# Transformer block step: attention, spatial gating, output projection and routed experts

A Trainium2 kernel in Tile, and a series of changes to it. Each change is traced through the code, then its result is given.

The kernel carries 512 prompt tokens and 64 sample tokens through modulated normalisation, input projection, attention, gating, output projection and a routed expert stage. In the middle phase `in_turn` interleaves the generators `sample_chain`, `prompt_chain`, `decode_all` and `bulk`, and keys of `done` such as `"decoded"`, `"last"` and `"sampled"` say when a generator may go on. Many SBUF tiles come from rings with a fixed number of slots, and in the middle phase PSUM banks come in the kinds `acc`, `w`, `s` and `x`. `route` marks the chosen experts in `M` and `E`; `order_experts` then forms prefixes over token tiles in `cum`, in the tile order 4, 0, 1, 2, 3, and `positions` turns `M` and `cum` into pair positions with three matmuls. Recorded tile accesses give the semaphores that order engines and DMAs.

## The inputs

The reference program's inputs, by name, type and shape:

~~~text
x_prompt: float32 [1, 512, 1024]
x_sample: float32 [8, 8, 1024]
c_prompt: float32 [1, 1024]
c_sample: float32 [8, 1024]
cache_k: float32 [80, 1, 128, 4, 128]
cache_v: float32 [80, 1, 128, 4, 128]
page_table: int32 [8, 8]
w_ada: float32 [1, 1024, 6144]
b_ada: float32 [1, 6144]
w_in: float32 [1, 1024, 2560]
w_o: float32 [1, 1024, 1024]
lam_q1: float32 [1, 64]
lam_k1: float32 [1, 64]
lam_q2: float32 [1, 64]
lam_k2: float32 [1, 64]
g_subln: float32 [1, 128]
rel_bias: float32 [32, 4]
g_sg_ln: float32 [1, 4, 128]
b_sg_ln: float32 [1, 4, 128]
w_s: float32 [1, 4, 128, 128]
b_s: float32 [1, 4, 128]
w_rg: float32 [1, 1024, 4]
b_rg: float32 [1, 4]
w_re: float32 [1, 1024, 16]
b_re: float32 [1, 16]
w_gate: float32 [1, 16, 1024, 512]
w_up: float32 [1, 16, 1024, 512]
w_down: float32 [1, 16, 512, 1024]
g_final: float32 [1024]
~~~

## The kernel

This version passes the check below. Parts that the changes do not touch are left out, as marked.

~~~python
import math
from contextlib import ExitStack
import numpy as np
import concourse.bass as bass
import concourse.tile as tile
from concourse import mybir
from concourse._compat import with_exitstack
F32 = mybir.dt.float32
F32R = mybir.dt.float32r
I32 = mybir.dt.int32
AF = mybir.ActivationFunctionType
ALU = mybir.AluOpType
AX = mybir.AxisListType
PSUM = bass.MemoryType.PSUM
DRAM = bass.MemoryType.DRAM
D = 1024
NTOK = 576
EPS = 1e-6
LAM_INIT = 0.8 - 0.6 * math.exp(-0.3 * 0)
NEG = -1e30
WLEN = 1160
W0P = 776
NBIG = 4
NSMALL = 9
NSTAT = 2 * NBIG + NSMALL
NOVER = 24
NJOB = NSTAT + NOVER
AHEAD = 10
HURRY = 4
MAX_EXACT = 16
def _bucket(n):
    n = np.maximum(n, 0)
    nf = np.maximum(n, 1).astype(np.float32)
    large = MAX_EXACT + (np.log(nf / np.float32(MAX_EXACT)) / np.float32(np.log(128 / MAX_EXACT))
                         * np.float32(32 - MAX_EXACT)).astype(np.int32)
    large = np.minimum(large, 31)
    return np.where(n < MAX_EXACT, n, large)
class _Cols:
    def __init__(self):
        self.parts = []
        self.at = {}
        self.n = 0
    def add(self, name, a):
        a = np.asarray(a, np.float32)
        full = np.zeros((128, a.shape[1]), np.float32)
        full[:a.shape[0]] = a
        self.at[name] = (self.n, self.n + a.shape[1], a.shape[0])
        self.parts.append(full)
        self.n += a.shape[1]
def _constants():
    c, d = _Cols(), _Cols()
    i = np.arange(128)
    c.add("ident", np.eye(128))
    c.add("before", i[:, None] < i[None, :])
# ... lines 55 to 64 left out
    c.add("hmask", hm)
    st = np.zeros((128, 9))
    for g in range(4):
        st[32 * g + np.arange(9), np.arange(9)] = 1
    st[127, :] = 1
    c.add("selt", st)
    c.add("selb", st[:, np.append(1 + np.arange(64) // 8, 0)])
    sg = np.zeros((128, 20))
    sg[i[i % 32 < 20], i[i % 32 < 20] % 32] = 1
    c.add("selg", sg)
    c.add("iota_r", np.tile(i, (128, 1)))
    c.add("iota_j", np.tile(np.arange(NOVER), (128, 1)))
    row = 128 * np.arange(5)[None] + i[:, None]
    c.add("pair", np.concatenate([row + 1, row + NTOK + 1], 1))
    c.add("trash", i[:, None] + 2 * NTOK + 1)
    c.add("pid2", 2 * i[:, None] + np.arange(2)[None])
    c.add("iota_e", np.tile(np.arange(16), (128, 1)))
    c.add("rev_e", np.tile(15 - np.arange(16), (128, 1)))
    c.add("pri", np.tile(4 - np.arange(4), (128, 1)))
# ... lines 84 to 94 left out
    d.add("rep", np.tile(np.eye(8), (1, 8)))
# ... lines 96 to 104 left out
_AT, _AT_START, _CONST, _START = _constants()
@with_exitstack
def step_kernel(ctx, tc, a, dbg=None):
# ... lines 108 to 112 left out
    V, A, G, S = nc.vector, nc.scalar, nc.gpsimd, nc.sync
    keep = tc.keep_in_program_order
    def pool(name, bufs=1, stack=ctx, **kw):
        return stack.enter_context(tc.tile_pool(name=name, bufs=bufs, **kw))
# ... lines 117 to 120 left out
    def ring(p, n, tag):
        return lambda name, dt=F32: p.tile([128, n], dt, tag=tag, name=name)
# ... lines 123 to 131 left out
    def tiny(shape, name, dt=F32, bufs=4):
        return small_tiles.tile(shape, dt, name=name, bufs=bufs)
    kinds = {}
    def open_banks(**n):
        banks.close()
        kinds.clear()
        for kind, bufs in n.items():
            kinds[kind] = pool("p" + kind, bufs, banks, space=PSUM, reuse_waits="tile")
    def bank(kind, name="bank"):
        kind = kind if kind in kinds else "w"
        return kinds[kind].tile([128, 512], F32, tag=kind, name=name)
    open_banks(acc=4, w=4)
    def rows_of(row, n, parts=128):
        return bass.AP(tensor=row.tensor, offset=row.offset, ap=[[0, parts], [1, n]])
    blob = con.tile([128, _CONST.shape[1]], F32, name="blob")
    startt = vslot("startt")
    def C(name):
        table, at = (startt, _AT_START) if name in _AT_START else (blob, _AT)
        lo, hi, rows = at[name]
        return table[:rows, lo:hi]
# ... lines 152 to 160 left out
    class T:
        matmul = staticmethod(lambda *a, **kw: on_pe(nc.tensor.matmul, *a, **kw))
        transpose = staticmethod(lambda *a, **kw: on_pe(nc.tensor.transpose, *a, **kw))
    def arrival(us):
        nonlocal loaded
        loaded = max(loaded, clock) + us
        return loaded + 2.0
    def in_turn(*streams):
        nonlocal clock
        live = [[g, 0.0] for g in streams]
        while live:
# ... lines 172 to 177 left out
            try:
                wait = next(live[n][0])
                live[n][1] = clock + wait if isinstance(wait, (int, float)) else wait
            except StopIteration:
                del live[n]
# ... lines 183 to 187 left out
    for t in range(4):
        xin.append(wpage("x"))
        S.dma_start(xin[t], x_prompt[0, t * 128:(t + 1) * 128])
    xs = page("xs")[:64]
    S.dma_start(xs, x_sample.rearrange("b q d -> (b q) d"))
    ms0 = vslot("ms0")
    for j in range(2):
        A.dma_start(ms0[127:128, :].rearrange("p (q j f) -> p j q f", q=4, j=2)[:, j],
                    b_ada[0:1, j * 1024:(j + 1) * 1024].rearrange("p (q f) -> p q f", q=4))
    ident, ones = C("ident"), C("ones")
    mhalf = con.tile([128, 8], F32, name="mhalf")
    G.memset(mhalf, -0.5)
    def rsqrt(src, parts, n, scale):
        t = tiny([128, 8], "rsq")
        V.tensor_scalar(t[:parts, :n], src, scale, EPS, op0=ALU.mult, op1=ALU.add)
        r = tiny([128, 8], "rsr")
        G.tensor_tensor(r[:parts, :n], t[:parts, :n], mhalf[:parts, :n], op=ALU.pow)
        return r[:parts, :n]
    def split(raw, h, l):
        A.copy(h, raw)
        return V.tensor_tensor(l, raw, h, op=ALU.subtract)
    pc = bank("w")
    for k in range(8):
        T.transpose(pc[:, k * 9:(k + 1) * 9], crow[:, k * 128:(k + 1) * 128], ident[:9, :9])
    cT = ph.tile([128, 8, 32], F32, name="cT")
    V.memset(cT, 0.0)
    ce = tiny([128, 72], "ce", bufs=1)
    A.activation(ce, pc[:, :72], AF.Exp, scale=-1.0)
    V.tensor_scalar(ce, ce, 1.0, None, op0=ALU.add)
# ... lines 217 to 219 left out
    def ada_rows(banks_, tile_of):
        for k0 in (0, 4):
            ws = [tile_of(k) for k in range(k0, k0 + 4)]
            for cc, pm in enumerate(banks_):
                for g in range(4):
                    T.matmul(pm[32 * g:32 * g + 32, :], cT[:, k0 + g, :], ws[g][:, cc * 512:(cc + 1) * 512],
                             start=(k0 == 0), stop=(k0 > 0))
    modd = dram.tile([4, 65, 1024], F32, name="modd")
    def ada_rest(j):
        ws = [vslot("wada") for _ in range(4)]
        for k in range(8):
            S.dma_start(ws[k // 2][:, (k % 2) * 1024:(k % 2 + 1) * 1024],
                        w_ada[0, k * 128:(k + 1) * 128, (j + 2) * 1024:(j + 3) * 1024])
        tile_of = lambda k: ws[k // 2][:, (k % 2) * 1024:(k % 2 + 1) * 1024]
        ms, mr = page("modsb"), page("modr")
        pms = [bank("acc"), bank("acc")]
        ada_rows(pms, tile_of)
        S.dma_start(ms[127:128, :], b_ada[0:1, (j + 2) * 1024:(j + 3) * 1024])
        for cc in range(2):
            (A.copy if cc else V.tensor_copy)(ms[:127, cc * 512:(cc + 1) * 512], pms[cc][:127, :])
        if j < 3:
            pt = bank("w")
            for k in range(8):
                T.matmul(pt[:, 16 * k:16 * k + 9], ms[:, k * 128:(k + 1) * 128], C("selt"), start=True, stop=True)
            V.tensor_scalar(modT[:, j], pt[:, :128].rearrange("p (k r) -> p k r", k=8)[:, :, 0],
                            1.0 if j == 2 else 0.0, None, op0=ALU.add)
        for cc in range(2):
            pm = bank("w")
            T.matmul(pm[:65], C("selb"), ms[:, cc * 512:(cc + 1) * 512], start=True, stop=True)
            dst = mr[:65, cc * 512:(cc + 1) * 512]
            if j == 2:
                V.tensor_scalar(dst, pm[:65], 1.0, None, op0=ALU.add)
            else:
                V.tensor_copy(dst, pm[:65])
        S.dma_start(modd[j], mr[:65])
    MOD = {"g1": 0, "sh2": 1, "sc2": 2, "g2": 3}
    def load_mod(m, nm, sample):
        S.dma_start(m, modd[MOD[nm], :64, :] if sample else rows_of(modd[MOD[nm], 64:65, :], 1024))
        return m
    xT = [vslot("xT"), vslot("xT")]
    for t in range(4):
        sq = page("sq")
        ss = tiny([128, 1], "ss")
        A.activation(sq, xin[t], AF.Square, accum_out=ss)
        V.tensor_scalar(xin[t], xin[t], rsqrt(ss, 128, 1, 1.0 / D), None, op0=ALU.mult)
        for k2 in range(2):
            pb = bank("w")
            for k in range(4):
                T.transpose(pb[:, k * 128:(k + 1) * 128], xin[t][:, (4 * k2 + k) * 128:(4 * k2 + k + 1) * 128], ident)
            (A.copy if k2 else V.tensor_copy)(
                xT[k2].rearrange("p (k t) -> p k t", k=4)[:, :, t * 128:(t + 1) * 128],
                pb.rearrange("p (k t) -> p k t", k=4))
    sq = page("sq")
    ss = tiny([128, 1], "ss")
    A.activation(sq[:64], xs, AF.Square, accum_out=ss[:64])
    V.tensor_scalar(xs, xs, rsqrt(ss[:64], 64, 1, 1.0 / D), None, op0=ALU.mult)
    pxs = bank("w")
    for k in range(8):
        T.transpose(pxs[:, k * 64:(k + 1) * 64], xs[:, k * 128:(k + 1) * 128], ident[:64, :64])
    h1s = half("h1s").rearrange("p (k b q) -> p k b q", k=8, b=8)
    V.tensor_copy(h1s, pxs.rearrange("p (k b q) -> p k b q", k=8, b=8))
    shT = ph.tile([128, 8, 9], F32, name="shT")
    scT = ph.tile([128, 8, 9], F32, name="scT")
    hs = ph.tile([128, 8, 128], F32R, name="hs")
# ... lines 284 to 319 left out
    def mm3(out, x, w, first, last):
        T.matmul(out, x[0], w[0], start=first, stop=False)
        T.matmul(out, x[0], w[1], start=False, stop=False)
        T.matmul(out, x[1], w[0], start=False, stop=last)
    def mm2(out, x, w, first, last):
        T.matmul(out, x, w[0], start=first, stop=False)
        T.matmul(out, x, w[1], start=False, stop=last)
    qTs = ph.tile([128, 4, 64], F32, name="qTs")
    kTs = ph.tile([128, 4, 64], F32, name="kTs")
    vsm = [x.tile([64, 512], F32, name="vsm") for x in (pd, ph)]
    mgs = mid.tile([64, 1024], F32, name="mgs")
    modT = mid.tile([128, 3, 8], F32, name="modT")
    def load_win(c, k2):
        raw = wpage("win")
        S.dma_start(raw.rearrange("p (k f) -> p k f", k=2),
                    w_in[0, k2 * 256:(k2 + 1) * 256, c * 512:(c + 1) * 512].rearrange("(k p) f -> p k f", p=128))
        return raw
    def z_steps(c, done, sample, load, ahead=None):
        acc = [bank("acc") for _ in range(4)]
        sb = bank("x")
        ws = {}
        def prepare(k2):
            if k2 < 4:
                raw = load(c, k2)
                wh, wl = wpage("winh", F32R), wpage("winl", F32R)
                split(raw, wh, wl)
                ws[k2] = [[x[:, k * 512:(k + 1) * 512] for x in (wh, wl)] for k in range(2)]
# ... lines 347 to 394 left out
    def attention_tables():
# ... lines 396 to 409 left out
        bw = dram.tile([4, WLEN], F32, name="bw")
# ... lines 411 to 444 left out
    lam = ph.tile([128, 1], F32, name="lam")
    nlam = ph.tile([128, 1], F32, name="nlam")
    cfac = pd.tile([128, 1], F32, name="cfac")
    biasP = ph.tile([128, 4, 256], F32, name="biasP")
    far = ph.tile([128, 4], F32, name="far")
    biasD = pd.tile([128, 1024], F32, name="biasD")
    snew = pd.tile([128, 8, 64], F32, name="snew")
    junk = mid.tile([128, 128], F32, name="junk")
    gsub = mid.tile([128, 128], F32, name="gsub")
    kvi = pd.tile([128, 8, 4], I32, name="kvi")
# ... lines 455 to 463 left out
    def gather(t, view, idx):
        G.indirect_dma_start(out=t, out_offset=None, in_=view,
                             in_offset=bass.IndirectOffsetOnAxis(ap=idx, axis=0))
        return t
# ... lines 468 to 470 left out
    qbd = pd.tile([128, 8, 4, 32], F32, name="qbd")
    mxn = pd.tile([128, 8], F32, name="mxn")
# ... lines 473 to 491 left out
    def decode_all():
        kr, vr = ([[None] * 4 for _ in range(8)] for _ in range(2))
        def fetch(t, slot, view, b, ns):
            if b < 8:
                for n in ns:
                    t[b][n] = gather(slot("kvraw"), view, kvi[:, b, n:n + 1])
                    done["kv", b, n, view is cv] = arrival(1.46)
        def scores(b, hf, P):
            yield ("kv", b, 2 * hf + 1, False)
            sp = bank("s")
            for pair in range(2):
                kts = []
                for h in (2 * pair, 2 * pair + 1):
                    pk = bank("w")
                    for j in range(4):
                        T.transpose(pk[:, j * 128:(j + 1) * 128],
                                    kr[b][2 * hf + j // 2][:, (j % 2) * 512 + h * 128:(j % 2) * 512 + (h + 1) * 128], ident)
                    kts.append(half("ktr"))
                    (V.tensor_copy if h % 2 else A.copy)(kts[-1], pk)
                yield 1.1
                for h in (2 * pair, 2 * pair + 1):
                    T.matmul(sp[32 * h:32 * h + 32, :], qbd[:, b, h, :], kts[h % 2], start=True, stop=True)
                yield 0.0
            V.tensor_tensor(P[:, hf * 512:(hf + 1) * 512], sp, biasD[:, hf * 512:(hf + 1) * 512], op=ALU.add)
            fetch(kr, kslot, ck, b + 1, (2 * hf, 2 * hf + 1))
            if hf == 0:
                fetch(vr, vslot, cv, b + 1, (0, 1))
        def softmax(b, P):
            Pn = tiny([128, 64], "Pn", bufs=2)
            mx = tiny([128, 1], "mxd")
            V.reduce_max(mx, P, axis=AX.X)
            V.tensor_scalar(mx, mx, mxn[:, b:b + 1], -1.0, op0=ALU.max, op1=ALU.mult)
            sm = tiny([128, 2], "smd")
            A.activation(P, P, AF.Exp, bias=mx, accum_out=sm[:, 0:1])
            A.activation(Pn, snew[:, b, :], AF.Exp, bias=mx, accum_out=sm[:, 1:2])
            st = tiny([128, 1], "std")
            V.tensor_tensor(st, sm[:, 0:1], sm[:, 1:2], op=ALU.add)
            V.reciprocal(st, st)
            cb = tiny([128, 32], "cbd", bufs=2)
            V.tensor_scalar(cb, C("cmask"), st, cfac, op0=ALU.mult, op1=ALU.mult)
            done["P", b] = clock + 5.5
            return P, Pn, cb
        def values(b, P, Pn, cb):
            yield ("P", b)
            pa = bank("s")
            for j in range(8):
                T.matmul(pa[:, j * 32:(j + 1) * 32], P[:, j * 128:(j + 1) * 128], cb, start=True, stop=True)
            T.matmul(pa[:64, 256:288], Pn, cb, start=True, stop=True)
            aT = half("aTd")
            A.copy(aT[:, :256], pa[:, :256])
            V.tensor_copy(aT[:64, 256:288], pa[:64, 256:288])
            yield 0.9
            yield ("kv", b, 3, True)
            po = bank("s")
            for j in range(8):
                g = j % 4
                T.matmul(po[32 * g:32 * g + 32, :], aT[:, j * 32:(j + 1) * 32],
                         vr[b][j // 2][:, (j % 2) * 512:(j % 2 + 1) * 512], start=(j < 4), stop=(j >= 4 and g > 0))
            T.matmul(po[0:32, :], aT[:64, 256:288], vsm[0], start=False, stop=True)
            om = half("omd")
            V.tensor_tensor(om.rearrange("p (h d) -> p h d", h=4), po.rearrange("p (h d) -> p h d", h=4),
                            C("hmask")[:, :, None].to_broadcast([128, 4, 128]), op=ALU.mult)
            fetch(vr, vslot, cv, b + 1, (2, 3))
            yield 1.2
            pq = bank("s")
            T.matmul(pq[:64, :], C("selo")[:, 56 - 8 * b:120 - 8 * b], om, start=True, stop=True)
            if b == 0:
                V.tensor_copy(oacc, pq[:64, :])
            else:
                V.tensor_tensor(oacc, pq[:64, :], oacc, op=ALU.add)
        fetch(kr, kslot, ck, 0, range(4))
        fetch(vr, vslot, cv, 0, range(4))
        before = None
        for b in range(8):
            P = page("Pd")
            yield from scores(b, 0, P)
            if before:
                yield from values(b - 1, *before)
            yield from scores(b, 1, P)
            before = softmax(b, P)
        for k in range(8):
            load_wo(k, kslot if k < 4 else vslot)
        yield from values(7, *before)
        done["decoded"] = clock + 1.0
    def subln(o, p):
        b3 = [p, 4, 128]
        o3 = o.rearrange("p (h d) -> p h d", h=4)
        va = tiny([128, 4], "va")
        for h in range(4):
            A.activation(junk[:p], o3[:, h, :], AF.Square, accum_out=va[:p, h:h + 1])
        rs = rsqrt(va[:p], p, 4, 1.0 / 128)
        V.tensor_tensor(o3, o3, rs[:, :, None].to_broadcast(b3), op=ALU.mult)
        V.tensor_tensor(o3, o3, gsub[:p, None, :].to_broadcast(b3), op=ALU.mult)
    def prompt_scores(h, i, qT, kT):
        n = (i + 1) * 128
        near = min(n, 256)
        P = page("Pp").rearrange("p (m k) -> p m k", m=2)
        outs = [bank("w")[:, :n] for m in range(2)]
        for m in range(2):
            r = slice(64 * m, 64 * m + 64)
            T.matmul(outs[m], qT[r, i * 128:(i + 1) * 128], kT[r, :n], start=True, stop=True)
        for m in range(2):
            V.tensor_tensor(P[:, m, n - near:n], outs[m][:, n - near:n], biasP[:, h, 256 - near:], op=ALU.add)
# ... lines 595 to 619 left out
    gln = ph.tile([128, 512], F32, name="gln")
    bln = ph.tile([128, 512], F32, name="bln")
    wsT = ph.tile([128, 4, 128], F32, name="wsT")
    bsT = ph.tile([128, 4], F32, name="bsT")
    sgr = ph.tile([64, 36], F32, name="sgr")
    bd = ph.tile([64, 4, 8, 8], F32, name="bd")
# ... lines 626 to 678 left out
    wr = mid.tile([128, 8, 20], F32, name="wr")
    br = mid.tile([128, 20], F32, name="br")
    wk = mid.tile([128, 8, 32], F32, name="wk")
    V.memset(wk[:, :, 20:32], 0.0)
    lg0 = mid.tile([128, 20], F32, name="lg0")
    L = mid.tile([128, 5, 20], F32, name="L")
    h2d = dram.tile([NTOK, 1024], F32, name="h2d")
    x1d = dram.tile([NTOK, 1024], F32, name="x1d")
    def rows_at(o):
        return slice(128 * o, min(128 * o + 128, NTOK)), (128 if o < 4 else 64)
    def x_rows(o):
        return x_sample.rearrange("b q d -> (b q) d") if o == 4 else x_prompt[0, o * 128:(o + 1) * 128]
    def router_tables():
# ... lines 692 to 696 left out
        V.tensor_copy(wr[:, :, 4:20], we0)
        S.dma_start(br[:, 0:4], rows_of(b_rg, 4))
        S.dma_start(br[:, 4:20], rows_of(b_re, 16))
        S.dma_start(wk[:, :, 0:4], w_rg[0].rearrange("(k p) g -> p k g", p=128))
        S.dma_start(wk[:, :, 4:20], w_re[0].rearrange("(k p) g -> p k g", p=128))
    def load_x(o, x):
        S.dma_start(x[:rows_at(o)[1]], x_rows(o))
        return x
    def mix_transposed(mg, m):
        for x in m:
            x.append(pslot("m", F32R))
        for k in range(4):
            pm = bank("acc")
            for t in range(4):
                T.transpose(pm[:, t * 128:(t + 1) * 128], mg[:, t, k * 128:(k + 1) * 128], ident)
            split(pm, *(x[-1][:, k * 512:(k + 1) * 512] for x in m))
            yield 0.0
    def out_weights(j):
        raw, wh, wl = wpage("wo"), wpage("woh", F32R), wpage("wol", F32R)
        S.dma_start(raw.rearrange("p (k f) -> p k f", k=8), w_o[0, :, j * 128:(j + 1) * 128].rearrange("(k p) f -> p k f", p=128))
        keep(split(raw, wh, wl))
        return wh, wl
    def out_cols(j, w, m, xs_, zT):
        px, pz = bank("acc"), bank("acc")
        for t in range(4):
            T.transpose(px[:, t * 128:(t + 1) * 128], xs_[t][:, j * 128:(j + 1) * 128], ident)
        for k in range(8):
            o = slice((k % 4) * 512, (k % 4 + 1) * 512)
            wk = [x[:, k * 128:(k + 1) * 128] for x in w]
            T.matmul(pz, wk[0], m[0][k // 4][:, o], start=(k == 0), stop=False)
            T.matmul(pz, wk[0], m[1][k // 4][:, o], start=False, stop=False)
            T.matmul(pz, wk[1], m[0][k // 4][:, o], start=False, stop=(k == 7))
            yield 0.0
        z = zT[j // 4][:, (j % 4) * 512:(j % 4 + 1) * 512]
        A.activation(z, pz, AF.Copy, scale=modT[:, 0, j:j + 1])
        V.tensor_tensor(z, z, px, op=ALU.add)
    def router_prompt():
        pl = bank("w")
        for k in range(8):
            T.matmul(pl[:, :20], modT[:, 1, k:k + 1].to_broadcast([128, 128]), wk[:, k, :20], start=(k == 0), stop=(k == 7))
        V.tensor_tensor(lg0, pl[:, :20], br, op=ALU.add)
        V.tensor_tensor(wk, wk, modT[:, 2, :, None].to_broadcast([128, 8, 32]), op=ALU.mult)
    def second_prompt(k2, xs_, zT, ss, sc2):
        cs = slice(k2 * 512, (k2 + 1) * 512)
        sq = half("sq2")
        pms = []
        def keep_rows(pm, o):
            x1 = half("x1")
            A.copy(x1, pm)
            S.dma_start(x1d[rows_at(o)[0], cs], x1)
        for o in range(4):
            pm = bank("acc")
            for k in range(4):
                T.transpose(pm[:, k * 128:(k + 1) * 128], zT[k2][:, k * 512 + o * 128:k * 512 + (o + 1) * 128], ident)
            keep(V.tensor_tensor(xs_[o][:, cs], pm, sc2[:, cs], op=ALU.mult))
            A.activation(sq, pm, AF.Square, accum_out=ss[:, o, k2:k2 + 1])
            pms.append(pm)
            if not k2:
                keep_rows(pms.pop(), o)
            yield 0.0
        pl = bank("s")
        for k in range(4):
            T.matmul(pl[32 * k:32 * k + 32, :], wk[:, 4 * k2 + k, :], zT[k2][:, k * 512:(k + 1) * 512],
                     start=True, stop=True)
        if k2:
            V.tensor_tensor(lgT[0], pl, lgT[0], op=ALU.add)
        else:
            lgT.append(half("lgT"))
            V.tensor_copy(lgT[0], pl)
        for o, pm in enumerate(pms):
            keep_rows(pm, o)
    def logits_prompt(ss):
        sr = tiny([128, 4], "ssr", bufs=1)
        V.tensor_tensor(sr, ss[:, :, 0], ss[:, :, 1], op=ALU.add)
        r = rsqrt(sr, 128, 4, 1.0 / D)
        pl = bank("x")
        for o in range(4):
            T.matmul(pl[:, 20 * o:20 * o + 20], lgT[0][:, o * 128:(o + 1) * 128], C("selg"), start=True, stop=True)
        s4 = [128, 4, 20]
        lg = L[:, 0:4, :]
        V.tensor_tensor(lg, pl[:, :80].rearrange("p (t e) -> p t e", t=4), r[:, :, None].to_broadcast(s4), op=ALU.mult)
        V.tensor_tensor(lg, lg, lg0[:, None, :].to_broadcast(s4), op=ALU.add)
        return r
    def norm_prompt(o, x, r, sh2):
        hp = wpage("h2p")
        A.mul(x, x, r[:, o:o + 1])
        G.tensor_tensor(hp.rearrange("t (k d) -> t d k", k=8), x.rearrange("t (d k) -> t d k", k=8),
                        sh2.rearrange("t (d k) -> t d k", k=8), op=ALU.add)
        S.dma_start(h2d[rows_at(o)[0], :], hp)
    def second_sample(wo, x, g1, sc2, sh2):
        mT = half("msT")
        load_x(4, x)
        pm = bank("w")
        for k in range(8):
            T.transpose(pm[:, k * 64:(k + 1) * 64], mgs[:, k * 128:(k + 1) * 128], ident[:64, :64])
        A.copy(mT, pm)
        yield 1.0
        yield ("wo", 7)
        pz = bank("w")
        for k in range(8):
            for cc in range(2):
                T.matmul(pz[64 * cc:64 * cc + 64, :], mT[:, k * 64:(k + 1) * 64], wo[k][:, cc * 512:(cc + 1) * 512],
                         start=(k == 0), stop=(k == 7))
        yield 0.6
        hi = half("zhi")
        A.copy(hi[:64], pz[64:128, :])
        for cc, z in enumerate((pz[:64], hi[:64])):
            cs = slice(cc * 512, (cc + 1) * 512)
            tm = half("gm")
            keep(V.tensor_tensor(tm[:64], z, g1[:, cs], op=ALU.mult))
            V.tensor_tensor(x[:64, cs], x[:64, cs], tm[:64], op=ALU.add)
        rows, p = rows_at(4)
        S.dma_start(x1d[rows, :], x[:p])
        h2, hp = page("h2"), page("h2p")
        s2 = tiny([128, 1], "ss2")
        A.activation(h2[:p], x[:p], AF.Square, accum_out=s2[:p])
        r = rsqrt(s2[:p], p, 1, 1.0 / D)
        V.scalar_tensor_tensor(h2[:p], x[:p], r, sc2[:p], op0=ALU.mult, op1=ALU.mult)
        V.tensor_tensor(hp[:p].rearrange("t (k d) -> t d k", k=8), h2[:p].rearrange("t (d k) -> t d k", k=8),
                        sh2[:p].rearrange("t (d k) -> t d k", k=8), op=ALU.add)
        S.dma_start(h2d[rows, :], hp[:p])
        yield 8.5
        hT = h2.rearrange("p (k t) -> p k t", k=8)
        for k2 in range(2):
            pm = bank("w")
            for k in range(4):
                kk = k2 * 4 + k
                T.transpose(pm[:, k * p:(k + 1) * p], hp[:p, kk * 128:(kk + 1) * 128], ident[:p, :p])
            A.copy(hT[:, k2 * 4:k2 * 4 + 4, :p], pm[:, :4 * p].rearrange("p (k t) -> p k t", k=4))
        yield 1.2
        pl = bank("x")
        for k in range(8):
            T.matmul(pl[:p, :20], hT[:, k, :p], wr[:, k, :], start=(k == 0), stop=(k == 7))
        V.tensor_tensor(L[:p, 4, :], pl[:p, :20], br[:p], op=ALU.add)
    M = mid.tile([128, 5, 16], F32, name="M")
    V.memset(M, 0.0)
    cum = mid.tile([128, 6, 16], F32, name="cum")
    V.memset(cum[:, 4, :], 0.0)
    E = mid.tile([128, 2, 5, 16], F32, name="E")
    V.memset(E[64:128, :, 4, :], 0.0)
    wts = con.tile([128, 5, 2], F32, name="wts")
    def route(P, t0, n):
        ts_ = slice(t0, t0 + n)
        lg = L[:P, ts_].rearrange("p t (r e) -> p t r e", e=4)
        def tl(shape, name):
            return tiny([128, 5] + shape, name, bufs=1)[:P, ts_]
        def first_max(v, rows, name):
            b4 = [P, n, rows, 4]
            m, mm, eq = tl([rows], name + "m"), tl([rows], name + "x"), tl([rows, 4], name + "e")
            V.reduce_max(m, v, axis=AX.X)
            V.tensor_tensor(eq, v, m[:, :, :, None].to_broadcast(b4), op=ALU.is_equal)
            V.tensor_tensor(eq, eq, C("pri")[:P, None, None, :].to_broadcast(b4), op=ALU.mult)
            V.reduce_max(mm, eq, axis=AX.X)
            V.tensor_tensor(eq, eq, mm[:, :, :, None].to_broadcast(b4), op=ALU.is_equal)
            return m, eq
        m1, o1 = first_max(lg, 5, "r1")
        og = o1[:, :, 0, :]
        le2 = tl([4, 4], "le2")
        V.scalar_tensor_tensor(le2, o1[:, :, 1:5, :], NEG, lg[:, :, 1:5, :], op0=ALU.mult, op1=ALU.add)
        m2, o2 = first_max(le2, 4, "r2")
        sh = [P, n, 4, 4]
        for j, o in ((0, o1[:, :, 1:5, :]), (1, o2)):
            V.tensor_tensor(E[:P, j, ts_, :].rearrange("p t (g e) -> p t g e", g=4),
                            og[:, :, :, None].to_broadcast(sh), o, op=ALU.mult)
        V.tensor_tensor(M[:P, ts_, :], E[:P, 0, ts_, :], E[:P, 1, ts_, :], op=ALU.add)
        d = tl([4], "rd")
        V.tensor_tensor(d, lg[:, :, 0, :], m1[:, :, 0:1].to_broadcast([P, n, 4]), op=ALU.subtract)
        A.activation(d, d, AF.Exp)
        gp = tl([], "gp")
        V.reduce_sum(gp, d, axis=AX.X)
        V.reciprocal(gp, gp)
        d2, e2 = tl([4], "rd2"), tl([], "e2")
        V.tensor_tensor(d2, m2, m1[:, :, 1:5], op=ALU.subtract)
        V.tensor_tensor(d2, d2, og, op=ALU.mult)
        V.reduce_sum(e2, d2, axis=AX.X)
        A.activation(e2, e2, AF.Exp)
        rr = tl([], "rr")
        V.tensor_scalar(rr, e2, 1.0, None, op0=ALU.add)
        V.reciprocal(rr, rr)
        V.tensor_tensor(wts[:P, ts_, 0], rr, gp, op=ALU.mult)
        V.tensor_tensor(wts[:P, ts_, 1], wts[:P, ts_, 0], e2, op=ALU.mult)
    s16 = [128, 16, 16]
    def st(shape, name, dt=F32):
        return mid.tile(shape, dt, name=name)
    work16 = mid.tile(s16, F32, name="work16")
    rank, base, cap = (st([128, 16], n) for n in ("rank", "base", "cap"))
    idxw = con.tile([128, 16, 2], I32, name="idxw")
    idxo = con.tile([128, NOVER, 2], I32, name="idxo")
    toti = con.tile([128, 1], I32, name="toti")
    NCOL = (NSTAT, NOVER)
    idxt, idxd = ([con.tile([128, n], I32, name=f"{x}{i}") for i, n in enumerate(NCOL)] for x in ("idxt", "idxd"))
    fixed = con.tile([128, NSTAT], F32, name="fixed")
    FAR = 128.0 * NJOB
    def positions():
        pp = bank("x")
        T.matmul(pp[:, :80], C("before"), M.rearrange("p t e -> p (t e)"), start=True, stop=False)
        T.matmul(pp[:, :80], ones, cum[:, 0:5].rearrange("p t e -> p (t e)"), start=False, stop=True)
        T.matmul(pp[:, 80:96], ones, cum[:, 5, :], start=True, stop=True)
        pos = tiny([128, 6, 16], "pos", bufs=2)
        V.tensor_copy(pos, pp[:, :96].rearrange("p (t e) -> p t e", e=16))
        return pos
    def pair_rows(slot, ncol, ring):
        se = tiny([128, 2, 5, 16], "se", bufs=1)
        V.tensor_tensor(se, E, slot[:, None].to_broadcast([128, 2, 5, 16]), op=ALU.mult)
        slots, sjf, srf = (tiny([128, 2, 5], x, bufs=1) for x in ("slots", "sjf", "srf"))
        V.reduce_sum(slots, se, axis=AX.X)
# ... lines 903 to 908 left out
        for t, k in ((0, 4), (4, 1)):
            orow = ring("orow").rearrange("p (j t r) -> p j t r", j=2, t=4)[:, :, :k]
            sh = [128, 2, k, 128]
            V.tensor_tensor(orow, C("iota_r")[:, None, None, :].to_broadcast(sh),
                            srf[:, :, t:t + k, None].to_broadcast(sh), op=ALU.is_equal)
            ojob = tiny([128, 2, 4, NOVER], "ojob", bufs=1)[:, :, :k, :ncol]
            sh = [128, 2, k, ncol]
            V.tensor_tensor(ojob, C("iota_j")[:, None, None, :ncol].to_broadcast(sh),
# ... lines 917 to 919 left out
            for m in range(k):
                p = 64 if t == 4 else 128
                for j in range(2):
                    T.matmul(pp[:, :ncol], orow[:p, j, m], ojob[:p, j, m],
                             start=(t + m + j == 0), stop=(t + j == 5))
        return pp[:, :ncol]
    def write_lists(pair, i):
        n = NCOL[i]
        pd1, pd2 = (tiny([128, 24], x, bufs=1)[:, :n] for x in ("pd1", "pd2"))
        V.tensor_scalar(pd1, pair, float(NTOK), -float(NTOK), op0=ALU.is_gt, op1=ALU.mult)
        V.scalar_tensor_tensor(pd1, pair, -1.0, pd1, op0=ALU.add, op1=ALU.add)
        V.tensor_scalar(idxt[i], pd1, 0.0, None, op0=ALU.max)
        V.tensor_scalar(pd2, pair, 0.0, C("trash"), op0=ALU.is_equal, op1=ALU.mult)
        V.scalar_tensor_tensor(idxd[i], pair, -1.0, pd2, op0=ALU.add, op1=ALU.add)
    def order_experts():
        two = tiny([128, 2, 16], "two", bufs=1)
        V.tensor_tensor(two, M[:, 0:4:2, :], M[:, 1:4:2, :], op=ALU.add)
        V.tensor_copy(cum[:, 0, :], M[:, 4, :])
        V.tensor_tensor(cum[:, 2, :], M[:, 4, :], two[:, 0, :], op=ALU.add)
        V.tensor_tensor(cum[:, 1, :], M[:, 4, :], M[:, 0, :], op=ALU.add)
        V.tensor_tensor(cum[:, 5, :], cum[:, 2, :], two[:, 1, :], op=ALU.add)
        V.tensor_tensor(cum[:, 3, :], cum[:, 2, :], M[:, 2, :], op=ALU.add)
        pos = positions()
        count = pos[:, 5, :]
        key = st([128, 16], "key")
        V.scalar_tensor_tensor(key, count, 16.0, C("rev_e"), op0=ALU.mult, op1=ALU.add)
        V.tensor_tensor(work16, key[:, None, :].to_broadcast(s16), key[:, :, None].to_broadcast(s16), op=ALU.is_gt)
        V.reduce_sum(rank, work16, axis=AX.X)
        V.tensor_tensor(work16, rank[:, None, :].to_broadcast(s16), C("iota_e")[:, :, None].to_broadcast(s16),
                        op=ALU.is_equal)
        V.tensor_tensor(work16, work16, C("iota_e")[:, None, :].to_broadcast(s16), op=ALU.mult)
        eid = st([128, 16], "eid")
        V.reduce_sum(eid, work16, axis=AX.X)
        V.scalar_tensor_tensor(idxw, eid[:, :, None].to_broadcast([128, 16, 2]), 256.0,
                               C("pid2")[:, None, :].to_broadcast([128, 16, 2]), op0=ALU.mult, op1=ALU.add)
        big = st([128, 16], "big")
        V.tensor_scalar(big, rank, float(NBIG), None, op0=ALU.is_lt)
        V.tensor_scalar(base, rank, float(NBIG), None, op0=ALU.min)
        V.tensor_tensor(base, base, rank, op=ALU.add)
        V.tensor_scalar(base, base, 128.0, None, op0=ALU.mult)
        V.tensor_scalar(cap, rank, float(NBIG + NSMALL), 64.0, op0=ALU.is_lt, op1=ALU.mult)
        V.scalar_tensor_tensor(cap, big, 192.0, cap, op0=ALU.mult, op1=ALU.add)
        yield 7.5
        slot = tiny([128, 5, 16], "slot", bufs=1)
        s5 = [128, 5, 16]
        V.tensor_tensor(slot, pos[:, :5], cap[:, None, :].to_broadcast(s5), op=ALU.is_ge)
        V.scalar_tensor_tensor(slot, slot, FAR, pos[:, :5], op0=ALU.mult, op1=ALU.add)
        V.tensor_tensor(slot, slot, base[:, None, :].to_broadcast(s5), op=ALU.add)
        V.tensor_copy(fixed, pair_rows(slot, NSTAT, modt))
        write_lists(fixed, 0)
# ... lines 970 to 1011 left out
    yd = dram.tile([2 * NTOK + 128, 1024], F32, name="yd")
# ... lines 1013 to 1017 left out
    def load_half(r, n):
        slot = {"p": pslot, "v": vslot}[raw_order[len(raws) % 12]]
        raws[r, n] = gather(slot("wraw"), (wgv, wuv, wdv)[n // 2], idxw[:, r, n % 2:n % 2 + 1])
    def load_tokens(j, p):
        xg = page("xg")
        G.indirect_dma_start(out=xg[:p], out_offset=None, in_=h2d[:, :],
                             in_offset=bass.IndirectOffsetOnAxis(ap=idxt[0][:p, j:j + 1], axis=0))
        return xg
    def put(y, j, p):
        G.indirect_dma_start(out=yd[:, :], out_offset=bass.IndirectOffsetOnAxis(ap=idxd[0][:p, j:j + 1], axis=0),
                             in_=y[:p], in_offset=None)
    def halves(raw):
        out = []
        for q in range(2):
            h, l = wpage("weh", F32R), wpage("wel", F32R)
            split(raw[:, q * 1024:(q + 1) * 1024], h, l)
            out.append((h, l))
        return out
# ... lines 1036 to 1174 left out
    def bulk():
# ... lines 1176 to 1180 left out
        norms += [lambda t=t: subln(mgA[:, t, :], 128) for t in range(4)]
        for n, wait in enumerate(z_steps(3, lambda t, pz, ev: ev(zu[:, t, :], pz), mgs[:, 512:], load_win, True)):
            if n % 3 == 2 and norms:
                norms.pop(0)()
            yield wait
        S.dma_start(nsgv_sample.rearrange("b l q g c -> (b l q) (g c)"), vsm[1])
        m = [[], []]
        yield from mix_transposed(mgA, m)
        yield from gating(zvs, zu)
        early.close()
        late = ctx.enter_context(ExitStack())
        modt = ring(pool("mx", 5, late, side="right", reuse_waits="tile"), 1024, "m")
        mods = [load_mod(modt(nm), nm, False) for nm in ("sc2", "sh2")]
        x1 = pslot("x1")
        xr.extend(load_x(o, x) for o, x in enumerate((x1[:, :1024], x1[:, 1024:], modt("x1"), modt("x1"))))
        ws = [out_weights(0)]
        yield from mix_transposed(zu, m)
        zT.extend([pslot("zT"), pslot("zT")])
        for j in range(8):
            if j < 7:
                ws.append(out_weights(j + 1))
            yield from out_cols(j, ws[j], m, xr, zT)
            if j == 6:
                yield from second_prompt(0, xr, zT, ss, mods[0])
        done["projected"] = clock
        done["last"] = clock + 1.4
    def load_wo(k, slot):
        wo.append(slot("wo"))
        S.dma_start(wo[k], w_o[0, k * 128:(k + 1) * 128, :])
        done["wo", k] = arrival(1.46)
    def prompt_chain():
        yield "last"
        yield from second_prompt(1, xr, zT, ss, mods[0])
        r = logits_prompt(ss)
        route(128, 0, 4)
        for o in range(4):
            norm_prompt(o, xr[o], r, mods[1])
        yield 8.0
        yield "sampled"
        lists = order_experts()
        wait = next(lists)
        for rn in plan[:HURRY]:
            load_half(*rn)
        yield wait
        for _ in lists:
            pass
    def sample_chain():
        nonlocal vslot, act0
        yield "decoded"
        g1, sc2, sh2 = (load_mod(t(nm)[:64], nm, True) for nm, t in (("g1", page), ("sc2", page), ("sh2", modt)))
        subln(oacc, 64)
        yield from second_sample(wo, page("x1s"), g1, sc2, sh2)
        decode.close()
        vslot = ring(pool("rv", 5, rv), 2048, "v")
        act0 = ring(pool("ra0", 3, decode, reuse_waits="tile"), 1024, "a")
        route(64, 4, 1)
        done["sampled"] = clock
    def spread(nb, ns):
        n = nb + ns - 3
        return "".join("b" if i < n and (i + 1) * nb // n > i * nb // n else "s" for i in range(nb + ns))
    plan, used, keys, at = [], [], {}, 0
    for r in range(NBIG):
        small = list(range(NBIG + NSMALL * r // NBIG, NBIG + NSMALL * (r + 1) // NBIG))
        jobs = {"b": [(r, (n,)) for n in range(6)], "s": [(q, ns) for q in small for ns in ((0, 2), (1, 3), (4, 5))]}
        for c in spread(6, 3 * len(small)):
            q, ns = jobs[c].pop(0)
            keys.setdefault(q, []).append(at)
            plan += [(q, n) for n in ns]
            used += [at] * len(ns)
            at += 1
    late = modt = mods = act0 = None
    zT, xr, wo, lgT = [], [], [], []
    ss = tiny([128, 4, 2], "ss2p", bufs=1)
    rv = ctx.enter_context(ExitStack())
    open_banks(acc=4, w=2, s=1, x=1)
    in_turn(sample_chain(), prompt_chain(), decode_all(), bulk())
    if dbg is not None:
        for nm, t_ in (("L", L), ("idxt", idxt[1]), ("idxo", idxo), ("toti", toti)):
            if nm in dbg:
                S.dma_start(dbg[nm], t_)
    events = []
    def add(key, fn):
        events.append((key, len(events), fn))
    def add_job(gen, keys):
        step = lambda: next(gen)
        add(keys[0] - 4.4, step)
        add(keys[0] - 1.4, step)
        for k in keys:
            add(k, step)
        add(keys[-1] + 1.6, step)
# ... lines 1271 to 1279 left out
    def until(key):
        while events and events[-1][0] < key:
            events.pop()[2]()
# ... lines 1283 to 1300 left out
    lp = ctx.enter_context(tc.tile_pool(name="loop", bufs=1, reuse_waits="tile"))
    fin = ring(pool("fin", 10, reuse_waits="tile"), 1024, "y")
    nover = nc.values_load(toti[0:1, 0:1], min_val=0, max_val=NOVER)
    with tc.For_i(0, nover, 1) as i:
        io = lp.tile([128, 4], I32, name="io")
# ... lines 1306 to 1308 left out
        xg = lp.tile([128, 1024], F32, name="lxg")
        G.indirect_dma_start(out=xg, out_offset=None, in_=h2d[:, :],
                             in_offset=bass.IndirectOffsetOnAxis(ap=io[:, 2:3], axis=0))
        lxT = lp.tile([128, 1024], F32, name="lxT")
# ... lines 1313 to 1318 left out
        def stream(view, hf):
            return gather(lp.tile([128, 2048], F32, name="lraw", bufs=2), view, io[:, hf:hf + 1])
# ... lines 1321 to 1329 left out
        sg = lp.tile([128, 512], F32, name="lsg")
# ... lines 1331 to 1378 left out
_INS = ['x_prompt', 'x_sample', 'c_prompt', 'c_sample', 'cache_k', 'cache_v', 'page_table', 'w_ada', 'b_ada',
        'w_in', 'w_o', 'lam_q1', 'lam_k1', 'lam_q2', 'lam_k2', 'g_subln', 'rel_bias', 'g_sg_ln', 'b_sg_ln',
        'w_s', 'b_s', 'w_rg', 'b_rg', 'w_re', 'b_re', 'w_gate', 'w_up', 'w_down', 'g_final']
_OUTS = [((1, 512, 1024), 'float32'), ((8, 8, 1024), 'float32'), ((1, 1, 512, 4, 128), 'float32'),
         ((1, 1, 512, 4, 128), 'float32'), ((8, 1, 8, 4, 128), 'float32'), ((8, 1, 8, 4, 128), 'float32'),
         ((8, 1, 8, 4, 128), 'float32')]
def kernel(**inputs):
# ... lines 1386 to 1391 left out
    for name, a in given:
        arrays[f"in_{name}_dram"] = a
        args.append(nc.dram_tensor(f"in_{name}_dram", a.shape, mybir.dt.from_np(a.dtype), kind="ExternalInput").ap())
    for i, (shape, dtype) in enumerate(_OUTS):
        dt = mybir.dt.from_np(np.dtype(dtype))
        args.append(nc.dram_tensor(f"out_{i}_dram", shape, dt, kind="ExternalOutput").ap())
# ... lines 1398 to 1402 left out
~~~

## The check

Each version is built for the chip and then run in the instruction-level simulator with its race detector on. The run must end, and the outputs must be finite and agree with the reference within bounds. A version can fail by a data race (a PSUM bank conflict among them), a semaphore race, a deadlock, NaN or inf, wrong values, a read of memory that it has not written, or a refusal by the build. The simulator fills memory that was never written with NaN and refuses most reads of bytes that still belong to an earlier tile. Tile gives a tile its slot at its first write; tiles of one tag take their slots in the order in which the code first writes them, while other ready work may be reordered; a deadlock over slots is found when the kernel is built.

## Change 1, to the kernel above

~~~diff
--- before.py
+++ after.py
@@ -803,7 +803,7 @@
         for cc, z in enumerate((pz[:64], hi[:64])):
             cs = slice(cc * 512, (cc + 1) * 512)
             tm = half("gm")
-            keep(V.tensor_tensor(tm[:64], z, g1[:, cs], op=ALU.mult))
+            V.tensor_tensor(tm[:64], z, g1[:, cs], op=ALU.mult)
             V.tensor_tensor(x[:64, cs], x[:64, cs], tm[:64], op=ALU.add)
         rows, p = rows_at(4)
         S.dma_start(x1d[rows, :], x[:p])
@@ -831,7 +831,7 @@
     M = mid.tile([128, 5, 16], F32, name="M")
     V.memset(M, 0.0)
     cum = mid.tile([128, 6, 16], F32, name="cum")
-    V.memset(cum[:, 4, :], 0.0)
+    V.memset(cum[:, 0, :], 0.0)
     E = mid.tile([128, 2, 5, 16], F32, name="E")
     V.memset(E[64:128, :, 4, :], 0.0)
     wts = con.tile([128, 5, 2], F32, name="wts")
~~~

The change drops the `keep` around the `g1` product in `second_sample` and moves the zero memset of `cum` from column 4 to column 0. Two things are to be checked: whether the `gm` tiles get their slots and values correctly without the fixed order, and whether every column of `cum` that `positions` reads holds its intended value by then.

In each of the two passes `tm = half("gm")` is first written by `V.tensor_tensor(tm[:64], z, g1[:, cs], op=ALU.mult)` and read once, by the addition into `x[:64, cs]`. The addition needs the product's output, so the read-after-write edge orders the pair without `keep`. Slots of a tag go out in the order in which the code first writes its tiles, and both `gm` tiles keep their places behind `msT` and `zhi`. This place holds.

`cum` has six columns. The memset now writes `cum[:, 0, :]`, which `V.tensor_copy(cum[:, 0, :], M[:, 4, :])` later overwrites. `order_experts` writes columns 0, 2, 1, 5 and 3; `route` writes `M`, `E` and `wts` and no column of `cum`. Column 4 has no writer left.

`positions` multiplies `ones` by `cum[:, 0:5]`, 80 values per partition, of which the 16 of column 4 were never written. The read is refused there. A chip would be harmed too, because leftover bytes would shift the positions of token tile 4.

Verdict: it reads memory that it has not written, or goes out of bounds.

Result: the version read memory that it had not written, or went out of bounds.

~~~text
RuntimeError: Attempt to read data for sbuf tensor cum_269 (id: 74) accessed memory that's partially uninitialized
~~~

## Change 2, to the kernel above

This one passes the check and is taken as given; a later change starts from it.

~~~diff
--- before.py
+++ after.py
@@ -205,7 +205,7 @@
         return r[:parts, :n]
     def split(raw, h, l):
         A.copy(h, raw)
-        return V.tensor_tensor(l, raw, h, op=ALU.subtract)
+        V.tensor_tensor(l, raw, h, op=ALU.subtract)
     pc = bank("w")
     for k in range(8):
         T.transpose(pc[:, k * 9:(k + 1) * 9], crow[:, k * 128:(k + 1) * 128], ident[:9, :9])
@@ -714,7 +714,7 @@
     def out_weights(j):
         raw, wh, wl = wpage("wo"), wpage("woh", F32R), wpage("wol", F32R)
         S.dma_start(raw.rearrange("p (k f) -> p k f", k=8), w_o[0, :, j * 128:(j + 1) * 128].rearrange("(k p) f -> p k f", p=128))
-        keep(split(raw, wh, wl))
+        split(raw, wh, wl)
         return wh, wl
     def out_cols(j, w, m, xs_, zT):
         px, pz = bank("acc"), bank("acc")
@@ -748,11 +748,9 @@
             pm = bank("acc")
             for k in range(4):
                 T.transpose(pm[:, k * 128:(k + 1) * 128], zT[k2][:, k * 512 + o * 128:k * 512 + (o + 1) * 128], ident)
-            keep(V.tensor_tensor(xs_[o][:, cs], pm, sc2[:, cs], op=ALU.mult))
+            V.tensor_tensor(xs_[o][:, cs], pm, sc2[:, cs], op=ALU.mult)
             A.activation(sq, pm, AF.Square, accum_out=ss[:, o, k2:k2 + 1])
             pms.append(pm)
-            if not k2:
-                keep_rows(pms.pop(), o)
             yield 0.0
         pl = bank("s")
         for k in range(4):
@@ -763,8 +761,10 @@
         else:
             lgT.append(half("lgT"))
             V.tensor_copy(lgT[0], pl)
-        for o, pm in enumerate(pms):
-            keep_rows(pm, o)
+        for o in range(4):
+            x1 = half("x1")
+            A.copy(x1, pms[o])
+            S.dma_start(x1d[rows_at(o)[0], cs], x1)
     def logits_prompt(ss):
         sr = tiny([128, 4], "ssr", bufs=1)
         V.tensor_tensor(sr, ss[:, :, 0], ss[:, :, 1], op=ALU.add)
@@ -797,13 +797,12 @@
             for cc in range(2):
                 T.matmul(pz[64 * cc:64 * cc + 64, :], mT[:, k * 64:(k + 1) * 64], wo[k][:, cc * 512:(cc + 1) * 512],
                          start=(k == 0), stop=(k == 7))
-        yield 0.6
         hi = half("zhi")
         A.copy(hi[:64], pz[64:128, :])
         for cc, z in enumerate((pz[:64], hi[:64])):
             cs = slice(cc * 512, (cc + 1) * 512)
             tm = half("gm")
-            keep(V.tensor_tensor(tm[:64], z, g1[:, cs], op=ALU.mult))
+            V.tensor_tensor(tm[:64], z, g1[:, cs], op=ALU.mult)
             V.tensor_tensor(x[:64, cs], x[:64, cs], tm[:64], op=ALU.add)
         rows, p = rows_at(4)
         S.dma_start(x1d[rows, :], x[:p])
@@ -1200,7 +1199,7 @@
             if j < 7:
                 ws.append(out_weights(j + 1))
             yield from out_cols(j, ws[j], m, xr, zT)
-            if j == 6:
+            if j == 5:
                 yield from second_prompt(0, xr, zT, ss, mods[0])
         done["projected"] = clock
         done["last"] = clock + 1.4
~~~

## Change 3, on top of change 2

~~~diff
--- before.py
+++ after.py
@@ -738,12 +738,8 @@
         V.tensor_tensor(wk, wk, modT[:, 2, :, None].to_broadcast([128, 8, 32]), op=ALU.mult)
     def second_prompt(k2, xs_, zT, ss, sc2):
         cs = slice(k2 * 512, (k2 + 1) * 512)
-        sq = half("sq2")
+        sq = wpage("sq2")[:, :512]
         pms = []
-        def keep_rows(pm, o):
-            x1 = half("x1")
-            A.copy(x1, pm)
-            S.dma_start(x1d[rows_at(o)[0], cs], x1)
         for o in range(4):
             pm = bank("acc")
             for k in range(4):
~~~

The change takes `sq` in `second_prompt` from the first 512 columns of a `wpage` tile instead of from `half`, and deletes the uncalled `keep_rows`. Two things are to be checked: whether the `wpage` ring can give `sq2` a slot among the `out_weights` tiles in both calls, and whether the remaining `half` tiles `lgT` and `x1` get their slots without `sq2` in that ring.

`out_weights` needs three `wpage` tiles at once, since `split` reads `raw` while it writes the last of `wh` and `wl`; the ring has at least three slots. At `j == 5` the order of first writes is `wo`, `woh`, `wol` for pass 6, then `sq2`, then the three for pass 7. Pass 6 holds its two halves until its matmuls, but its `raw` ends with the split, so a slot comes free for `sq2`. The Squares need only `pm`, which waits on nothing from pass 6 or 7, and the fourth Square ends `sq2`. In the second call all weight readers stand earlier in the code, and the next `wpage` request is `hp` in `norm_prompt`. The tile is 1024 wide, as `load_win` shows with two times 512, so `[:, :512]` lies inside it.

`half` now gets `lgT` and four `x1` in the first call, and four `x1` in the second. `lgT` keeps one slot until the `selg` matmuls. Each `x1` ends with its own DMA, so the others pass through the remaining slots. `keep_rows` has no caller left.

Verdict: it passes the check.

Result: the version passed the check.

## Change 4, on top of change 3

~~~diff
--- before.py
+++ after.py
@@ -569,8 +569,6 @@
                 yield from values(b - 1, *before)
             yield from scores(b, 1, P)
             before = softmax(b, P)
-        for k in range(8):
-            load_wo(k, kslot if k < 4 else vslot)
         yield from values(7, *before)
         done["decoded"] = clock + 1.0
     def subln(o, p):
@@ -787,12 +785,13 @@
             T.transpose(pm[:, k * 64:(k + 1) * 64], mgs[:, k * 128:(k + 1) * 128], ident[:64, :64])
         A.copy(mT, pm)
         yield 1.0
-        yield ("wo", 7)
         pz = bank("w")
         for k in range(8):
             for cc in range(2):
-                T.matmul(pz[64 * cc:64 * cc + 64, :], mT[:, k * 64:(k + 1) * 64], wo[k][:, cc * 512:(cc + 1) * 512],
+                T.matmul(pz[64 * cc:64 * cc + 64, :], mT[:, k * 64:(k + 1) * 64],
+                         wo[k // 2][:, (k % 2) * 1024 + cc * 512:(k % 2) * 1024 + cc * 512 + 512],
                          start=(k == 0), stop=(k == 7))
+            yield 0.0
         hi = half("zhi")
         A.copy(hi[:64], pz[64:128, :])
         for cc, z in enumerate((pz[:64], hi[:64])):
@@ -826,7 +825,7 @@
     M = mid.tile([128, 5, 16], F32, name="M")
     V.memset(M, 0.0)
     cum = mid.tile([128, 6, 16], F32, name="cum")
-    V.memset(cum[:, 4, :], 0.0)
+    V.memset(cum[:, 0, :], 0.0)
     E = mid.tile([128, 2, 5, 16], F32, name="E")
     V.memset(E[64:128, :, 4, :], 0.0)
     wts = con.tile([128, 5, 2], F32, name="wts")
@@ -1199,10 +1198,12 @@
                 yield from second_prompt(0, xr, zT, ss, mods[0])
         done["projected"] = clock
         done["last"] = clock + 1.4
-    def load_wo(k, slot):
-        wo.append(slot("wo"))
-        S.dma_start(wo[k], w_o[0, k * 128:(k + 1) * 128, :])
-        done["wo", k] = arrival(1.46)
+    def load_wo():
+        for k2 in range(4):
+            wo.append(vslot("wo"))
+            S.dma_start(wo[k2].rearrange("p (k f) -> p k f", k=2),
+                        w_o[0, k2 * 256:(k2 + 1) * 256, :].rearrange("(k p) f -> p k f", p=128))
+        done["wo"] = arrival(11.7)
     def prompt_chain():
         yield "last"
         yield from second_prompt(1, xr, zT, ss, mods[0])
@@ -1222,12 +1223,14 @@
     def sample_chain():
         nonlocal vslot, act0
         yield "decoded"
-        g1, sc2, sh2 = (load_mod(t(nm)[:64], nm, True) for nm, t in (("g1", page), ("sc2", page), ("sh2", modt)))
-        subln(oacc, 64)
-        yield from second_sample(wo, page("x1s"), g1, sc2, sh2)
         decode.close()
         vslot = ring(pool("rv", 5, rv), 2048, "v")
         act0 = ring(pool("ra0", 3, decode, reuse_waits="tile"), 1024, "a")
+        load_wo()
+        g1, sc2, sh2 = (load_mod(act0(nm)[:64], nm, True) for nm in ("g1", "sc2", "sh2"))
+        subln(oacc, 64)
+        yield "wo"
+        yield from second_sample(wo, page("x1s"), g1, sc2, sh2)
         route(64, 4, 1)
         done["sampled"] = clock
     def spread(nb, ns):
~~~

The change loads `w_o` as four double-width tiles after `decode.close()`, takes `g1`, `sc2` and `sh2` from the new `act0`, and moves the `cum` memset to column 0. Two things are to be checked: whether `second_sample`'s tiles can all get slots while those three are live, and whether every `cum` column that `positions` reads has been written.

`act0` becomes `ring(pool("ra0", 3, decode, reuse_waits="tile"), 1024, "a")`, three slots, and `g1`, `sc2` and `sh2` fill them. They stay live until the two `gm` products, the `scalar_tensor_tensor` and the addition into `hp`. `second_sample` asks for its own tiles through `half`, `page`, `bank` and `tiny`; none of its calls names `act0`, so it asks that ring for no fourth tile while the three are live. `load_wo` takes four of the five `rv` slots. The slots do not decide.

The memset now writes `cum[:, 0, :]`. `order_experts` still writes columns 0, 2, 1, 5 and 3, and column 0 is thereby written twice. `route` still ends with the two `wts` products and touches no `cum` column. Column 4 has no writer.

`prompt_chain` reaches `order_experts` after `"sampled"`, and `positions` reads `cum[:, 0:5]` as the moving operand against `ones`. Four of the five columns are written and the fifth is not, so the read is refused. A chip would add leftover bytes to the positions of the sample tile.

Verdict: it reads memory that it has not written, or goes out of bounds.

Result: the version read memory that it had not written, or went out of bounds.

~~~text
RuntimeError: Attempt to read data for sbuf tensor cum_269 (id: 74) accessed memory that's partially uninitialized
~~~

## Change 5, to the kernel above

~~~diff
--- before.py
+++ after.py
@@ -68,7 +68,6 @@
         st[32 * g + np.arange(9), np.arange(9)] = 1
     st[127, :] = 1
     c.add("selt", st)
-    c.add("selb", st[:, np.append(1 + np.arange(64) // 8, 0)])
     sg = np.zeros((128, 20))
     sg[i[i % 32 < 20], i[i % 32 < 20] % 32] = 1
     c.add("selg", sg)
@@ -224,7 +223,7 @@
                 for g in range(4):
                     T.matmul(pm[32 * g:32 * g + 32, :], cT[:, k0 + g, :], ws[g][:, cc * 512:(cc + 1) * 512],
                              start=(k0 == 0), stop=(k0 > 0))
-    modd = dram.tile([4, 65, 1024], F32, name="modd")
+    modd = dram.tile([4, 9, 1024], F32, name="modd")
     def ada_rest(j):
         ws = [vslot("wada") for _ in range(4)]
         for k in range(8):
@@ -243,18 +242,18 @@
                 T.matmul(pt[:, 16 * k:16 * k + 9], ms[:, k * 128:(k + 1) * 128], C("selt"), start=True, stop=True)
             V.tensor_scalar(modT[:, j], pt[:, :128].rearrange("p (k r) -> p k r", k=8)[:, :, 0],
                             1.0 if j == 2 else 0.0, None, op0=ALU.add)
+        pm = bank("w")
         for cc in range(2):
-            pm = bank("w")
-            T.matmul(pm[:65], C("selb"), ms[:, cc * 512:(cc + 1) * 512], start=True, stop=True)
-            dst = mr[:65, cc * 512:(cc + 1) * 512]
-            if j == 2:
-                V.tensor_scalar(dst, pm[:65], 1.0, None, op0=ALU.add)
-            else:
-                V.tensor_copy(dst, pm[:65])
-        S.dma_start(modd[j], mr[:65])
+            T.matmul(pm[32 * cc:32 * cc + 9], C("selt"), ms[:, cc * 512:(cc + 1) * 512], start=True, stop=True)
+        for cc in range(2):
+            V.tensor_scalar(mr[:9, cc * 512:(cc + 1) * 512], pm[32 * cc:32 * cc + 9], 1.0 if j == 2 else 0.0, None,
+                            op0=ALU.add)
+        S.dma_start(modd[j], mr[:9])
     MOD = {"g1": 0, "sh2": 1, "sc2": 2, "g2": 3}
     def load_mod(m, nm, sample):
-        S.dma_start(m, modd[MOD[nm], :64, :] if sample else rows_of(modd[MOD[nm], 64:65, :], 1024))
+        row = modd[MOD[nm], 0:1, :]
+        S.dma_start(m, bass.AP(tensor=row.tensor, offset=row.offset + 1024, ap=[[1024, 8], [0, 8], [1, 1024]])
+                    if sample else rows_of(row, 1024))
         return m
     xT = [vslot("xT"), vslot("xT")]
     for t in range(4):
~~~

The change stores nine modulation rows per `modd` entry instead of 65, puts both column halves in one bank, and has `load_mod` repeat each sample row eight times. Two things are to be checked: whether both `selt` products at partitions 0 and 32 of `pm` reach `mr` intact, and whether the hand-built `bass.AP` fits `m` and delivers the right row to each of 64 partitions.

`selt` has nine columns, so each product fills nine partitions by 512 columns, one full bank width. The first lands on partitions 0 to 8 of `pm`, the second on 32 to 40. The Trainium skill's page "PSUM — Partial Sum Buffer" states that a starting matmul clears bits, not data, and only in the quadrants that it writes; these are quadrants 0 and 1, and neither product is accumulated upon. Each `V.tensor_scalar` reads one of the two ranges into its own half of `mr[:9]`, adding 1.0 for `j == 2` and 0.0 otherwise. By the Trainium skill's page "SBUF — State Buffer" each operand has its own start address and the instruction one count of channels, so the second input can start at partition 32 while its output starts at 0. Both halves arrive before `S.dma_start(modd[j], mr[:9])` reads them.

Row 0 of an entry is the prompt row and rows 1 to 8 are the samples. `row.offset + 1024` is row 1, and `[[1024, 8], [0, 8], [1, 1024]]` walks rows 1 to 8, each eight times: 64 rows of 1024, the 65,536 elements of `m`, ending with the entry's ninth row. Partition p gets row 1 + p // 8, the index by which `selb` chose its column. The zero step repeats only the source. `rows_of(row, 1024)` gives row 0 to all 128 partitions.

Verdict: it passes the check.

Result: the version passed the check.

## Change 6, on top of change 3

~~~diff
--- before.py
+++ after.py
@@ -826,7 +826,7 @@
     M = mid.tile([128, 5, 16], F32, name="M")
     V.memset(M, 0.0)
     cum = mid.tile([128, 6, 16], F32, name="cum")
-    V.memset(cum[:, 4, :], 0.0)
+    V.memset(cum[:, 0, :], 0.0)
     E = mid.tile([128, 2, 5, 16], F32, name="E")
     V.memset(E[64:128, :, 4, :], 0.0)
     wts = con.tile([128, 5, 2], F32, name="wts")
@@ -927,13 +927,6 @@
         V.tensor_scalar(pd2, pair, 0.0, C("trash"), op0=ALU.is_equal, op1=ALU.mult)
         V.scalar_tensor_tensor(idxd[i], pair, -1.0, pd2, op0=ALU.add, op1=ALU.add)
     def order_experts():
-        two = tiny([128, 2, 16], "two", bufs=1)
-        V.tensor_tensor(two, M[:, 0:4:2, :], M[:, 1:4:2, :], op=ALU.add)
-        V.tensor_copy(cum[:, 0, :], M[:, 4, :])
-        V.tensor_tensor(cum[:, 2, :], M[:, 4, :], two[:, 0, :], op=ALU.add)
-        V.tensor_tensor(cum[:, 1, :], M[:, 4, :], M[:, 0, :], op=ALU.add)
-        V.tensor_tensor(cum[:, 5, :], cum[:, 2, :], two[:, 1, :], op=ALU.add)
-        V.tensor_tensor(cum[:, 3, :], cum[:, 2, :], M[:, 2, :], op=ALU.add)
         pos = positions()
         count = pos[:, 5, :]
         key = st([128, 16], "key")
~~~

The change moves the zero memset of `cum` from column 4 to column 0 and removes from `order_experts` the six instructions that form `two` and the `cum` columns. Two things are to be checked: whether `cum[:, 0:5]` holds each token tile's prefix when `positions` multiplies it by `ones`, and whether `cum[:, 5, :]` holds the totals from which `count` is taken.

In the version it starts from, `order_experts` wrote columns 0, 2, 1, 5 and 3 of `cum`, and the memset wrote column 4. After the change the memset writes `cum[:, 0, :]`, the six instructions are gone, and `route` writes only `M`, `E` and `wts`. One column of six has a writer. `positions` is now the first statement of `order_experts`. Its first matmul uses `M`, which a memset covers in full; its second multiplies `ones` by `cum[:, 0:5]`, 80 values per partition, of which 16 are zeros and 64 were never written. The read is refused at this operand.

The totals are a second fault. `cum[:, 5, :]` should hold the sum over all five token tiles, and `count = pos[:, 5, :]` is taken from it, but no line writes it. It is read by the third matmul into the same bank `pp`, behind the second in the code. Column 5 holds no written value at all, so the partial gap that the message reports is the one in columns 0 to 4.

On a chip both reads would bring leftover bytes into `pos` and `count`, and from there into ranks, slots and token lists.

Verdict: it reads memory that it has not written, or goes out of bounds.

Result: the version read memory that it had not written, or went out of bounds.

~~~text
RuntimeError: Attempt to read data for sbuf tensor cum_269 (id: 74) accessed memory that's partially uninitialized
~~~
